# A change to a kernel

A Trainium2 kernel in raw Bass. Each change is traced through the code before it is run; then its result is given, and at the end why.

## The inputs

From the reference program:

~~~python
D_MODEL = 1024
BATCH = 1
SEQ = 256
DEPTH = 2
GRID_W = 64
CTX_LEN = 256
HEAD_DIM = 64
BLK = 128
WINDOW = 128
ROPE_THETA = 10000.0
EPS = 1e-6
NEG = -1e30
N_HEADS_A = 8
N_KV_A = 2
GROUP_A = N_HEADS_A // N_KV_A
N_HEADS_B = 8
N_KV_B = 2
GROUP_B = N_HEADS_B // N_KV_B
QA_W = N_HEADS_A * HEAD_DIM
KVA_W = N_KV_A * HEAD_DIM
QB_W = N_HEADS_B * HEAD_DIM
KVB_W = N_KV_B * HEAD_DIM
IN_AB = QA_W + 2 * KVA_W + QB_W + 2 * KVB_W
AB_SPLITS = (QA_W, QA_W + KVA_W, QA_W + 2 * KVA_W, QA_W + 2 * KVA_W + QB_W, QA_W + 2 * KVA_W + QB_W + KVB_W)
MIX_AB = QA_W + QB_W
N_HEADS_C = 8
DV_C = 2 * HEAD_DIM
IN_C = 3 * N_HEADS_C * DV_C
MIX_C = N_HEADS_C * DV_C
N_GROUPS = 4
EXPERTS_PER_GROUP = 8
N_EXPERTS = N_GROUPS * EXPERTS_PER_GROUP
TOP_K = 2
D_EXPERT = 512
N_EVEN = (DEPTH + 1) // 2
N_ODD = DEPTH // 2
NSA_HEADS = 8
NSA_KV_GROUPS = 2
NSA_HEAD_DIM = 64
NSA_BRANCHES = 3
CMP_BLOCK = 32
CMP_STRIDE = 16
CMP_HIDDEN = 256
SEL_BLOCK = 64
N_SELECT = 16
N_LOCAL = 2
MLA_HEADS = 8
def setup_inputs(seed=0):
    out = dict(first_inputs(seed))
    for name, value in second_inputs(seed + 1).items():
        if name != "x":
            out[name + "_2"] = value
    return out
def setup_inputs(seed=0):
    import zlib
    import numpy as np
    out = dict(_drawn_inputs(seed))
    spreads = {}
    factors = {'norm_mix': 3.235,
     'qn_a': 8.0,
     'kn_a': 8.0,
     'sink_a': 8.0,
     'qn_b': 8.0,
     'kn_b': 8.0,
     'qn_c': 6.568,
     'kn_c': 6.87,
     'lam_c': 2.722,
     'b_group': 5.61,
     'b_expert': 8.0,
     'cmp_pos_k_2': 7.8,
     'mla_q_norm_2': 8.0,
     'mla_kv_norm_2': 3.194,
     'nsa_out_norm_2': 4.353,
     'mla_out_norm_2': 4.192,
     'mlp_norm_2': 2.843}
    for name, (base, spread) in spreads.items():
        noise = np.random.default_rng([zlib.crc32(name.encode()), seed]).standard_normal(out[name].shape)
        drawn = base * np.exp(spread * noise) if base else spread * noise
        out[name] = __import__('jax').numpy.asarray(drawn.astype(out[name].dtype))
    for name, factor in factors.items():
        out[name] = (out[name] * factor).astype(out[name].dtype)
    return out
~~~

## The kernel

This version passes the check below. Parts that the changes do not touch are left out, as marked.

~~~python
from contextlib import ExitStack, contextmanager
import numpy as np
import concourse.bass as bass
from concourse import mybir
P = 128
D = 1024
KB = D // P
DEPTH = 2
SEQ = 256
CTX = 256
TOK = SEQ + CTX
HD = 64
# ... lines 13 to 111 left out
        before = self.user.get(slot)
# ... lines 113 to 142 left out
def build(nc, t):
# ... lines 144 to 148 left out
    with ctx:
# ... lines 150 to 161 left out
        psum = ctx.enter_context(nc.psum_tensor("psum", [P, 8, 512], f32))
# ... lines 163 to 306 left out
        v_step, a_step, p_step = sem("v_step"), sem("a_step"), sem("p_step")
# ... lines 308 to 311 left out
        att_s, att_m, att_e, att_t, att_tv, att_ta, att_pv, att_o = (
            sem(n) for n in ("att_s", "att_m", "att_e", "att_t", "att_tv", "att_ta", "att_pv", "att_o"))
# ... lines 314 to 518 left out
        def _(act):
# ... lines 520 to 599 left out
            def mix_squares(l):
                act.wait_ge(mix_sums, l + 1)
                act.activation(sumsq[:, 1:3, 0], psum[:, 5, 0:2], ACT.Copy)
                for m in range(2):
                    act.wait_ge(att_o, 3 * l + (1, 3)[m])
# ... lines 605 to 934 left out
        def _(dve):
# ... lines 936 to 1150 left out
            def attention(l, groups):
# ... lines 1152 to 1203 left out
                def output(n):
# ... lines 1205 to 1211 left out
                    dve.tensor_tensor(g["out"].rearrange("p (u n) -> p u n", u=heads), o,
                                 rden[:, b, 0:heads, None].to_broadcast([P, heads, HD]), ALU.mult).then_inc(att_o, 1)
                    dve.wait_ge(att_o, so_far(att_o))
# ... lines 1215 to 1217 left out
                def finish(n):
                    if "gate" not in groups[n]:
                        output(n)
                    elif n in (2, 8):
# ... lines 1222 to 1956 left out
        def _(pe):
# ... lines 1958 to 1961 left out
            xn_in, rws, outs, picks = Tally(xn_ready), Tally(rows_ready), Tally(att_o), Tally(pick_ready)
# ... lines 1963 to 1973 left out
            def warm_up(out):
                pe.matmul(out, ident, con[:, 0:512], start=True, stop=True)
# ... lines 1976 to 2180 left out
            def output_T(l, j):
                m, h = j // 2, j % 2
                pe.wait_ge(att_o, 3 * l + (1, 3)[m])
# ... lines 2184 to 2213 left out
                                row_T(c)
            first_weights = []
            def token_half(bank, f, m):
                for k in range(KB):
                    inst = pe.matmul(bank[:, SEQ * f + P * m:SEQ * f + P * m + P], first_weights[k][:, P * f:P * f + P], hT[:, k, P * m:P * m + P],
                                     start=k == 0, stop=k == KB - 1)
                return inst
            def early_half(f):
                token_half(psum[:, 4 + (ai[0] + 1 - f) % 4, :], f, 0)
            def attention(l, groups):
                pe.wait_ge(v_free, v_done.value())
                pe.wait_ge(a_free, a_done.value())
                base = att_n[0]
                att_n[0] += len(groups)
                def scores(n):
                    g = groups[n]
                    if base + n >= 2:
                        pe.wait_ge(att_e, base + n - 1)
                    s = psum[:, 2 * ((base + n) % 2):2 * ((base + n) % 2) + 2, :].rearrange("p a n -> p (a n)")
                    order = range(len(g["scores"]))
                    if g.get("parted"):
                        order = [u for pair in zip(order[:len(order) // 2], order[len(order) // 2:]) for u in pair]
                    for u in order:
                        q, k = g["scores"][u]
                        at = score_at(g, u)
                        inst = pe.matmul(s[:, at:at + g["nk"]], q, k, start=True, stop=True)
                    inst.then_inc(att_s, 1)
                def turn(n):
                    if "gate" in groups[n]:
                        pe.wait_ge(att_p, 8 * l + sum("gate" in g for g in groups[:n]) + 1)
                    else:
                        pe.wait_ge(att_e, base + n + 1)
                    if base + n:
                        pe.wait_ge(att_tv, base + n)
                        pe.wait_ge(att_ta, base + n)
                    p = probs[:, (base + n) % 2, :]
                    for b in range(width(groups[n]) // P):
                        inst = transpose(psum[:, 4 + b // 4, P * (b % 4):P * (b % 4) + P], p[:, P * b:P * b + P])
                    inst.then_inc(att_t, 1)
                def values(n):
                    g = groups[n]
                    pe.wait_ge(att_tv, base + n + 1)
                    pe.wait_ge(att_ta, base + n + 1)
                    pT = probsT[:, (base + n) % 2, :]
                    if "gate" not in g:
                        if n == 9:
                            pe.wait_ge(att_o, 3 * l + 1)
                        if n == 10:
                            pe.wait_ge(nsa_squared, 2 * l + 2)
                        o, b = psum[:, 7 - n // 10, :], 0
                        for u, vs in enumerate(g["pv"]):
                            for m, vb in enumerate(vs):
                                inst = pe.matmul(o[:, HD * u:HD * u + HD], pT[:, P * b:P * b + P], vb, start=m == 0, stop=m == len(vs) - 1)
                                b += 1
                        inst.then_inc(att_pv, 1)
                        return
                    o = psum[:, 6, :]
                    if g["kv"] is None:
                        if n:
                            pe.wait_ge(nsa_squared, 2 * l + 1)
                        v = g["pv_all"].rearrange("p h n -> p (h n)")
                        for t in range(4):
                            pe.matmul(o[:, P * t:P * t + P], v[:, P * t:P * t + P], pT[:, 0:P], start=t == 0, stop=False)
                        return
                    nb, last = g["nk"] // P, n in (2, 8)
                    p4 = pT.rearrange("p (s t b n) -> p s t b n", s=2, b=nb, n=P)
                    for i, kv in enumerate(g["kv"]):
                        for b in range(nb):
                            for s in range(2):
                                inst = pe.matmul(o[64 * s:64 * s + 64, 256 * kv:256 * kv + 256], g["v"][kv][b], p4[:, s, 2 * i:2 * i + 2, b, :],
                                                 start=False, stop=last and b == nb - 1 and kv == 1)
                    if last:
                        inst.then_inc(nsa_summed, 1)
                scores(0)
                scores(1)
                for n in range(len(groups)):
                    if n + 2 < len(groups):
                        scores(n + 2)
                    if n + 1 == len(groups):
                        output_T(l, 1)
# ... lines 2294 to 2299 stand in the diff
                values(len(groups) - 1)
            def attention_ab():
                pe.wait_ge(v_free, v_done.value())
                pe.wait_ge(a_free, a_done.value())
                def half(x, s):
                    return x[64 * s:64 * s + 64]
                def scores(n):
                    g = AB_STEPS[n]
                    nk, cols = g["nk"], slice(P * g["tile"], P * g["tile"] + P)
                    if n >= 2:
                        pe.wait_ge(ab_exp, n - 1)
                    for t in range(g["wide"]):
                        for s in range(2):
                            inst = pe.matmul(psum[:, 2 * (n % 2) + s, nk * t:nk * t + nk], half(qT, s)[:, 4 * g["kind"] + g["pair"] + t, cols],
                                             half(kD, s)[:, g["kv"], 0:nk], start=True, stop=True)
                    inst.then_inc(ab_scored, 1)
                def evacuated(n):
                    pe.wait_ge(ab_tv, n)
                    pe.wait_ge(ab_ta, min(n, AB_WIDE))
                def spread(n):
                    g = AB_STEPS[n]
                    pe.wait_ge(ab_inverse, n + 1)
                    if g["unit"]:
                        pe.wait_ge(ab_copied, g["unit"])
                    for j in range(4):
                        for s in range(2):
                            column = inv_unit[:, g["unit"] % 2, j, s:s + 1].to_broadcast([P, HD])
                            inst = pe.matmul(half(psum, s)[:, 7, P * j:P * j + P], column, ident, start=True, stop=True)
                    inst.then_inc(ab_spread, 1)
                def turn(n):
                    pe.wait_ge(ab_exp, n + 1)
                    if n:
                        evacuated(n)
                    p = probs_ab[n % 4]
                    for b in range(8):
                        inst = transpose(psum[:, 4 + b // 4, P * (b % 4):P * (b % 4) + P], p[:, P * b:P * b + P])
                    inst.then_inc(ab_turned, 1)
                def values(n):
                    g = AB_STEPS[n]
                    evacuated(n + 1)
                    if g["first"] and g["unit"]:
                        pe.wait_ge(ab_out, g["unit"])
                    blocks, wide = g["nk"] // P, g["wide"]
                    pT = probsT[:, n % 2, :].rearrange("p (s t b n) -> p s t b n", s=2, t=wide, b=blocks)
                    o = psum[:, 6, P * g["pair"]:P * (g["pair"] + wide)]
                    v = HD * g["kv"]
                    for b in range(blocks):
                        for s in range(2):
                            inst = pe.matmul(half(o, s), vA[:, b, v:v + HD], pT[:, s, :, b, :], start=b == 0, stop=b == blocks - 1)
                    if g["last"]:
                        inst.then_inc(ab_pv, 1)
                scores(0)
                scores(1)
                for _ in range(2):
                    warm_up(psum[:, 6, :])
                for n in range(len(AB_STEPS)):
                    if n + 2 < len(AB_STEPS):
                        scores(n + 2)
                    turn(n)
                    if AB_STEPS[n]["last"]:
                        spread(n)
                    if n:
                        values(n - 1)
                values(len(AB_STEPS) - 1)
            def attention_c():
                pe.wait_ge(value_made, 7)
                pe.wait_ge(a_free, a_done.value())
                def scores(n):
                    tile, h = C_STEPS[n]
                    if n >= 2:
                        pe.wait_ge(c_exp, n - 1)
                    for s in range(2):
                        x = slice(64 * s, 64 * s + 64)
                        inst = pe.matmul(psum[:, 2 * (n % 2) + s, :], qC[x, h, P * tile:P * tile + P], kT[x, h, :], start=True, stop=True)
                    inst.then_inc(c_scored, 1)
                def turn(n):
                    pe.wait_ge(c_mixed, n + 1)
                    if n >= 2:
                        pe.wait_ge(c_ta, n - 1)
                    for b in range(4):
# ... lines 2380 to 2392 left out
                for _ in range(2):
                    warm_up(psum[:, 6, :])
# ... lines 2395 to 2843 left out
            for l in range(DEPTH):
                if l:
                    warm_up(psum[:, 6, :])
# ... lines 2847 to 3078 left out
~~~

## The check

Each version is built for the chip and then run in the instruction-level simulator with its race detector on. The run must end, and the outputs must be finite and agree with the reference within bounds. A version can fail by a data race, a semaphore race, a deadlock, NaN or inf, wrong values, a read of memory that it has not written, or a refusal by the build. The simulator fills memory that was never written with NaN and refuses most reads of bytes that still belong to an earlier tile.

## Change 1, to the kernel above

~~~diff
--- before.py
+++ after.py
@@ -2294,6 +2294,8 @@
                     if n == 0:
                         for _ in range(2):
                             warm_up(psum[:, 7, :])
+                    elif n in (1, 2, 5, 6):
+                        warm_up(psum[:, 7, :])
                     turn(n)
                     if n:
                         values(n - 1)
~~~

### Trace

**Step 1. The hunk.** In the PE `attention(l, groups)` loop, trips n = 1, 2, 5 and 6 now issue `warm_up(psum[:, 7, :])` before `turn(n)`. Each is `pe.matmul(out, ident, con[:, 0:512], start=True, stop=True)`. It overwrites all 512 columns of PSUM bank 7 on 128 partitions. No semaphore is waited on or incremented.

**Step 2. Legality.** The output is 512 fp32 columns, exactly one bank. The operands `ident` and `con` are the ones the n = 0 trip already uses in this loop, so they are written by then. No new name appears and the size is allowed. The build has nothing to refuse here.

**Step 3. Who else writes bank 7 in this loop?** `scores` uses banks 0 to 3. `turn` uses `4 + b // 4`; the group pairs share banks 0-1 and 2-3, so width is at most 1024 and this means banks 4 and 5. Gate values use `psum[:, 6, :]`. Non-gate values use `psum[:, 7 - n // 10, :]`, which is bank 7 for n up to 9 and bank 6 for n = 10. The reader is DVE `output(n)`, which ends `.then_inc(att_o, 1)`.

**Step 4. How many non-gate groups, and where?** `att_p` is counted as `8 * l + ...`, so a layer has eight gate groups. `att_o` is counted as `3 * l + ...`, and non-gate groups increment it through `output(n)`, so there are three. That makes eleven groups, n = 0 to 10. Groups 9 and 10 are non-gate by the waits in `values`. Since `if n == 9: pe.wait_ge(att_o, 3 * l + 1)` guards bank 7 against an earlier output, the third non-gate group lies before 9. `last = n in (2, 8)` marks the ends of two gate accumulations. Each starts with a `kv is None` group. The third non-gate group thus lies outside 2 and 8. The group list itself is left out. The regular placement is gates 0, 1, 2, then non-gate 3, then gates 4 to 8. The edited trips 1, 2 and 5, 6 follow the two `kv is None` groups 0 and 4 in that layout.

**Step 5. Trips 1 and 2.** Trip 0: `scores(2)`, two warm-ups in bank 7, `turn(0)`. Trip 1: `scores(3)`, new warm-up, `turn(1)`, `values(0)` into bank 6. Trip 2: `scores(4)`, new warm-up, `turn(2)`, `values(1)` into bank 6. Bank 7 holds no result yet. Writes on the PE complete in program order, and the entry waits on `v_free` and `a_free` precede even the trip 0 warm-ups. These two trips are closed.

**Step 6. Trips 4 and 5, non-gate at 3.** Trip 4: `turn(4)`, then `values(3)` writes its heads into bank 7 and increments `att_pv`. Trip 5: `scores(7)` waits `att_e >= base + 6`, which is the exponential of group 5. Then the new warm-up writes all of bank 7. Is group 3's `output` finished by then? That is `att_o >= 3 * l + 1`. The PE's latest waits are `att_tv` and `att_ta >= base + 4` in `values(3)`, and `att_e >= base + 6` in `scores(7)`. The first two precede group 3's matmuls. The exponential works on scores issued in trip 3, so by the printed lines it needs nothing from `values(3)`. Whether the DVE lines left out put a dependency behind `output(3)` cannot be seen. No printed wait supplies one.

**Step 7. What the collision does.** The DVE can start reading bank 7 once `att_pv` arrives, while the PE writes it. The Trainium skill's PSUM page states that two engines on one bank and quadrant at once raise a collision, so they must be kept apart by semaphore. Even if only the order slips, the warm-up replaces the attention result.

**Step 8. Trip 6.** Before its warm-up the PE passes `turn(5)` with an `att_p` wait and `values(4)`, which if `kv is None` waits `nsa_squared >= 2 * l + 1`. That concerns the first tile's bank 6 sum, not `att_o`. With the non-gate group at 3 or 4, trip 6 is also exposed. At 5, 6 or 7, its `values` would follow the last new warm-up and bank 7 would be untouched.

**Step 9. Trips 7 to 10.** No warm-up is added. `values(9)` in trip 10 keeps its `att_o` wait. No increment or wait changed, so no deadlock or semaphore race arises.

**Step 10. Weighing.** The existing `att_o` wait before `values(9)` shows that bank 7 needs release by `output`. The warm-ups in trips 5 and 6 come earlier and carry no such wait. With the non-gate group at its regular place 3, the race detector should meet an unordered PE write against the DVE read of bank 7, before any comparison of values. The doubt is the unseen group order and the DVE's order of work. The forecast is a data race.

Verdict before the run: it fails with a data race (chance of passing: 33 in 100).

### Result

The version failed with a data race.

~~~text
PsumBankConflict: PSUM bank conflict (core 0): DVE READ(psum) and the earlier PE WRITE(psum) both use PSUM bank 7, partitions 0-31, and nothing orders them: the earlier instruction is PE instruction #4073 and engine DVE is only synchronized with PE instructions through #4068.
Prior Instruction I-10161 :  PE Matmult out=[dt.float32@psum_set+3584:[[4096, 128], [1, 512]]] in=[dt.float32@con_set:[[1951, 128], [1, 512]], dt.float32@con_set:[[1951, 128], [1, 128]]] start_tensor_calc=True stop_tensor_calc=True tile_size=(128, 128) tile_position=(0, 0) 
Current Instruction I-4712 : DVE TensorTensor wait:S[v_step]>=439 out=[dt.float32@rows_set+512:[[4096, 128], [1, 512]]] in=[dt.float32@psum_set+3584:[[4096, 128], [1, 512]], dt.float32@rden_set+24:[[32, 128], [1, 8], [0, 64]]] op=AluOpType.mult  update:S[att_o]++1
~~~

## Trying a fix

Step 6 found it: matmul #4073 writing `psum_set+3584` is likely trip 5's `warm_up`, four `scores(7)` matmuls past #4068, while the `att_o` TensorTensor reads bank 7. Trip 6 shares the slip. Bank 4, released by `turn`'s own waits, avoids waiting on a possibly later `output`.

~~~diff
--- before.py
+++ after.py
@@ -2295,6 +2295,10 @@
                         for _ in range(2):
                             warm_up(psum[:, 7, :])
-                    elif n in (1, 2, 5, 6):
+                    elif n in (1, 2):
                         warm_up(psum[:, 7, :])
+                    elif n in (5, 6):
+                        pe.wait_ge(att_tv, base + n)
+                        pe.wait_ge(att_ta, base + n)
+                        warm_up(psum[:, 4, :])
                     turn(n)
                     if n:
~~~

Trips 5 and 6 leave bank 7 alone. Their warm-ups write bank 4 only after `att_tv` and `att_ta` release the previous transposes, and `turn(n)` then overwrites the columns it uses. `turn` already makes both waits before its first transpose, so no new deadlock arises. The remaining risk is an unseen reader of bank 4 or a fault behind trips 1 and 2. Both look unlikely, so a pass is expected. Chance of passing: 91 in 100.

The patched version passed the check.

The patched version passed in the check, though it was not run on a chip. The patch cures the fault: trips 5 and 6 no longer write bank 7. It gives up their overlap with the copying out of group n - 1's transposes, since the warm-ups now follow those waits. That the message's warm-up is trip 5's, after four score matmuls, was a guess at the left-out group list. Trip 6's half was not tested alone.

## Why change 1 failed

Rule, from the message and the Trainium skill's PSUM page: TensorE may not write a bank while VectorE reads it in the same 32-partition quadrant, so something must order the two, or the two must use different banks or quadrants.

Before the change, this loop's warm-ups stood only at n == 0, before the loop had put any result in bank 7. After the first output, the next values into that bank are guarded by `if n == 9: pe.wait_ge(att_o, 3 * l + 1)`. The change wrote bank 7 between that output's values and this guard, with no such wait.

A chip can be harmed: if the two accesses overlap, the skill page gives a collision error and wrong reads, and if the warm-up comes first, `start=True` overwrites the result.

The trace in hindsight. The forecast was right, and by the real cause. Step 6 decided it, and it holds.

Steps 4 and 6 rested on a guess that the first non-gate group is 3, since the group list is left out. The gap from #4068 to #4073 fits that place, with group 3's values before trip 5's warm-up, but it would also fit group 4's values before trip 6's. The result also settles step 6's doubt about DVE order: no hidden dependency covered the read.

Step 8's exposure of trip 6 was not run on its own; the patched version moves that warm-up to bank 4 too. Step 5's closure of trips 1 and 2 agrees with the pass, where those warm-ups stay in bank 7 without a wait.

To carry over. When a dummy matmul is added to later trips of a pipelined loop, list the trips in which its PSUM bank holds a result, and check that a wait on the PE before the dummy matmul orders it after the reader's read. That is a wait on the semaphore the reader raises after its read, or on one whose increment is itself ordered after that read. Otherwise choose a bank whose release the PE already waits for.
